# A change to a kernel

A Trainium2 kernel in raw Bass. Each change is traced through the code before it is run; then its result is given, and at the end why.

## The inputs

From the reference program:

~~~python
D_MODEL = 1024
BATCH = 1
SEQ = 2048
DEPTH = 1
D_MIX = 2 * D_MODEL
S5_WIDTH = D_MIX // 4
S5_GROUP = 16
S5_GROUPS = S5_WIDTH // S5_GROUP
S5_STATE = 64
S5_DT_MIN = 1e-3
S5_DT_MAX = 1e-1
SSD_HEADDIM = 64
SSD_WIDTH = 3 * D_MIX // 8
SSD_HEADS = SSD_WIDTH // SSD_HEADDIM
SSD_GROUPS = 2
SSD_STATE = 128
SSD_CONV = 4
SSD_CHUNK = 128
SSD_XBC = SSD_WIDTH + 2 * SSD_GROUPS * SSD_STATE
MLSTM_WIDTH = D_MIX - S5_WIDTH - SSD_WIDTH
MLSTM_HEADS = 6
MLSTM_VDIM = MLSTM_WIDTH // MLSTM_HEADS
MLSTM_QKDIM = MLSTM_VDIM // 2
MLSTM_QK = MLSTM_HEADS * MLSTM_QKDIM
MLSTM_CONV = 4
MLSTM_CHUNK = 64
D_FF = ((8 * D_MODEL // 3 + 255) // 256) * 256
NORM_EPS = 1e-6
IN_SPLIT_SIZES = (S5_WIDTH, SSD_WIDTH, SSD_XBC, SSD_HEADS, 2 * MLSTM_QK, MLSTM_WIDTH,
                  MLSTM_HEADS, MLSTM_HEADS, MLSTM_WIDTH)
D_IN = sum(IN_SPLIT_SIZES)
kernel_name = "hybrid_s5_ssd_mlstm_parallel_heads"
~~~

The reference program's inputs, by name, type and shape:

~~~text
x: float32 [1, 2048, 1024]
norm_pre_mix: float32 [1, 1024]
w_in: float32 [1, 1024, 4888]
s5_lambda_re: float32 [1, 32, 64]
s5_lambda_im: float32 [1, 32, 64]
s5_log_step: float32 [1, 32]
s5_b_re: float32 [1, 32, 64, 16]
s5_b_im: float32 [1, 32, 64, 16]
s5_c_re: float32 [1, 32, 16, 64]
s5_c_im: float32 [1, 32, 16, 64]
s5_d: float32 [1, 32, 16]
s5_w_glu: float32 [1, 512, 512]
s5_b_glu: float32 [1, 512]
ssd_conv_w: float32 [1, 4, 1280]
ssd_conv_b: float32 [1, 1280]
ssd_dt_bias: float32 [1, 12]
ssd_a_log: float32 [1, 12]
ssd_d: float32 [1, 12]
ssd_norm: float32 [1, 768]
mlstm_conv_w: float32 [1, 4, 768]
mlstm_conv_b: float32 [1, 768]
mlstm_b_i: float32 [1, 6]
mlstm_b_f: float32 [1, 6]
w_out: float32 [1, 2048, 1024]
norm_post_mix: float32 [1, 1024]
norm_pre_ffn: float32 [1, 1024]
w_gate: float32 [1, 1024, 2816]
w_up: float32 [1, 1024, 2816]
w_down: float32 [1, 2816, 1024]
norm_post_ffn: float32 [1, 1024]
~~~

## The kernel

This version passes the check below. Parts that the changes do not touch are left out, as marked.

~~~python
import math
from contextlib import ExitStack
import concourse.bass as bass
import numpy as np
from concourse import mybir
F32 = mybir.dt.float32
F32R = mybir.dt.float32r
ALU = mybir.AluOpType
ACT = mybir.ActivationFunctionType
ds = bass.ds
P = 128
T, D = 2048, 1024
KD = D // P
TT = T // P
NB = 512
# ... lines 16 to 19 left out
XW, HS, HD, NG, NS = 768, 12, 64, 2, 128
VW, HM, DK, DV = 768, 6, 64, 128
# ... lines 22 to 24 left out
UT, CT, CTT = 4, 16, 12
# ... lines 26 to 36 left out
    def sb(name, shape, dt=F32):
        return ctx.enter_context(nc.sbuf_tensor(name, shape, dt))
# ... lines 39 to 44 left out
def step(eng, ins, sem, value):
    ins.then_inc(sem, 1)
    eng.wait_ge(sem, value)
# ... lines 48 to 51 left out
class Chain:
    def __init__(self, eng, sem):
        self.eng, self.sem, self.base, self.k = eng, sem, 0, 0
# ... lines 55 to 60 left out
    def __call__(self, ins):
        self.k += 1
        step(self.eng, ins, self.sem, self.base + self.k)
# ... lines 64 to 72 left out
def phase_channels(nc, x_t, gain_pre, w_chan, conv_w, conv_b, ident, lam_re, lam_im, log_step, b_re, b_im, c_re, c_im, skip,
# ... lines 74 to 81 left out
    with ExitStack() as ctx:
        sb, ps, sem = scope(nc, ctx)
# ... lines 84 to 115 left out
        const_in, set_ok, act_chain, dve_chain = (sem("c_" + s) for s in ("const_in", "set_ok", "act_chain", "dve_chain"))
# ... lines 117 to 132 left out
        def _(sp):
# ... lines 134 to 141 left out
            def send_record(e, at, part, sent, made):
                sp.wait_ge(made, e + 1)
                width = part.shape[-1]
                sp.dma_start(rec_dram[2 * e:2 * e + 2, :, at:at + width].rearrange("q p m -> p q m"), part).then_inc(sent, 16)
# ... lines 146 to 183 left out
            def send_tok(c):
                m, q = divmod(c, BLK)
                if m < CTT:
# ... lines 187 to 220 left out
            for b in range(2):
                sp.wait_ge(tok_sent[b], 16 * CTT * BLK // 2)
        @block.scalar
        def _(act):
# ... lines 225 to 283 left out
            act.wait_ge(set_ok, 1)
# ... lines 285 to 317 left out
        def _(dve):
# ... lines 319 to 334 left out
            def taps(c):
                m, s = c // BLK, c % RING
                dve.wait_ge(evac_ok, BLK * FIRST + c + 1)
                if c >= RING:
                    if m - 1 < CTT:
# ... lines 340 to 350 left out
            def token_major(c):
                if c // BLK < CTT:
# ... lines 353 to 419 left out
            def rotations():
# ... lines 421 to 427 left out
                for part in (lo_t, hi_t):
                    chain(nc.vector.memset(part[:, :, 0, 0:1], 1.0))
                    chain(nc.vector.memset(part[:, :, 1, 0:1], 0.0))
                    for n in (1, 2, 4, 8):
                        c, s = (a.unsqueeze(2).to_broadcast([P, Q, n]) for a in now)
                        t = tmp.rearrange("p q n -> p (q n)")[:, 0:Q * n].rearrange("p (q n) -> p q n", q=Q)
                        product(part[:, :, 0, n:2 * n], part[:, :, 1, n:2 * n], c, s, part[:, :, 0, 0:n], part[:, :, 1, 0:n], t)
# ... lines 435 to 487 left out
            nc.vector.memset(ones[:], 1.0).then_inc(set_ok, 1)
# ... lines 489 to 516 left out
        def _(pe):
# ... lines 518 to 552 left out
            def transposes(c):
                if c // BLK < CTT:
# ... lines 555 to 558 left out
                        last = nc.tensor.transpose(tr_banks[:, c % 2, a * P:(a + 1) * P],
                                                   conv[:, c % RING, a * P:(a + 1) * P], ident_sb[:])
                    last.then_inc(tr_ok, 1)
            def setup(c):
                e, s = divmod(c, 8)
                if s == 2:
                    pe.wait_ge(w_ok, e + 1)
                    if e >= 1:
                        pe.wait_ge(wt_ok, e)
                        pe.wait_ge(kern_ok, e)
                    for q in range(2):
                        for r, w in enumerate((w_re, w_im)):
                            last = nc.tensor.transpose(wt_bank[:, (2 * q + r) * P:(2 * q + r + 1) * P],
                                                       w[:, q].rearrange("p h j -> p (h j)"), ident_sb[:])
                    last.then_inc(wt_tr, 1)
                elif s == 5:
                    pe.wait_ge(ca_ok, e + 1)
                    pe.wait_ge(wt_ok, e + 1)
                    for g in range(2):
                        lanes = slice(g * S5P, (g + 1) * S5P)
                        for q in range(2):
                            for r, b_in in enumerate((bbr, bbi)):
                                last = nc.tensor.matmul(k_banks[g][:, q, :],
                                                        b_in[lanes, 2 * e + q, :], ca[lanes, q, r, 0:J * S5H],
                                                        start=r == 0, stop=r == 1)
                    last.then_inc(k_mm, 1)
            pe.wait_ge(set_ok, 1)
            sums(0)
            pe.wait_ge(wlo_ok, 1)
            for q in range(BLK):
                first_products(q)
                if q + 1 < BLK:
                    sums(q + 1)
                products(1, q)
            pe.wait_ge(const_in, 64)
            for n in range(2, TILES):
                for q in range(BLK):
                    products(n, q)
                    c = BLK * (n - FIRST) + q
                    if c >= 2:
                        transposes(c - 2)
                    if c >= 0:
                        setup(c)
ROWS = 64
FR, IR = 32, 64
NBC = HS + HM
B_T, C_T, K_T, Q_T = (0, 1), (2, 6), 3, 7
X_C, B_C, K_C = 0, XW, XW + NG * NS + NS
HG = HS // NG
GW = HG * HD
HP = HM // 2
DA = DV + 1
NT = (XW + VW) // P
LOADS = 4
MH = 3
MASKED = (12, 15, 0, 3, 6, 9)
KM = DMIX // P
WG, WM = 4, 2
GK = XW // P
UNITS_T = 9
GROUPS_T = 5
SLOTS = BLK * UNITS_T * 4
def mixer_memory(nc):
    with ExitStack() as ctx:
        def sb(name, shape, dt=F32):
            return ctx.enter_context(nc.sbuf_tensor("m_" + name, shape, dt))
        tok_cols = sb("tok_cols", [P, TT, 4, ROWS])
        bc0, ch0, tk0, zo0 = sb("bc0", [P, NBC, P]), sb("ch0", [P, CT - CH0, P]), sb("tk0", [P, CTT * P]), sb("zo0", [P, XW + VW])
        ident_sb, mask, skip, gain = sb("ident", [P, P]), sb("mask", [P, P]), sb("skip", [P, HS]), sb("gain", [P, GK])
        decay, decay_m = sb("decay", [P, HS, TT]), sb("decay_m", [P, HP, TT])
        c_state = sb("c", [P, HP, DA])
        sb("pad_a", [P, 640])
        bc1, ch1 = sb("bc1", [P, NBC, P]), sb("ch1", [P, CT - CH0, P])
        c_old, den, stat = sb("c_old", [P, HP, DA]), sb("den", [P, 3, 2, HP]), sb("stat", [P, 4, NG])
# ... lines 633 to 649 stand in the diff
    w_raw = gate_rows[:, 0:WM * NB].rearrange("p (k m) -> p k m", k=WM)
    va = gate_rows[:, WM * NB:WM * NB + HM * DA].rearrange("p (h v) -> p h v", h=HM), va1
    AHEAD, AHEAD_MASK, AHEAD_EXP, AHEAD_W = 112, 124, 132, 116
    (expo_ok, mask_ok, xde_ok, xskip_ok, ve_ok, offs_ok) = (
        sem("m_" + n) for n in ("expo_ok", "mask_ok", "xde_ok", "xskip_ok", "ve_ok", "offs_ok"))
    (qk_mm, cb_mm, off_mm, diag_mm, state_mm, inter_mm, pv_mm, c_mm, tr_ok, acc_mm) = (
        sem("m_" + n) for n in ("qk_mm", "cb_mm", "off_mm", "diag_mm", "state_mm", "inter_mm", "pv_mm", "c_mm", "tr_ok",
                                "acc_mm"))
    (g_ok, gm_ok, off_read, diag_read, gated_ok, h_ok, inter_read, num_ok, c_ok, mean_ok, y_ok, ylo_ok) = (
        sem("m_" + n) for n in ("g_ok", "gm_ok", "off_read", "diag_read", "gated_ok", "h_ok", "inter_read",
                                "num_ok", "c_ok", "mean_ok", "y_ok", "ylo_ok"))
    (ssq_ok, yn_ok, yhi_ok, part_ok, whi_ok, wlo_ok) = (
        sem("m_" + n) for n in ("ssq_ok", "yn_ok", "yhi_ok", "part_ok", "whi_ok", "wlo_ok"))
    bc_in = sem("m_bc_in0"), sem("m_bc_in1")
    const_in, in_, w_in = sem("m_const_in"), (sem("m_in0"), sem("m_in1")), sem("m_w_in")
    y_sent, part_sent = (sem("m_y_sent0"), sem("m_y_sent1")), (sem("m_part_sent0"), sem("m_part_sent1"))
    dve_chain, act_chain, pool_chain, set_ok = (sem("m_" + s) for s in ("dve_chain", "act_chain", "pool_chain", "set_ok"))
    def split(slot, part):
        g, r = divmod(slot - AHEAD_W - 2, 4)
        if r == 0 and 0 <= g < NT // WM:
            part(g)
    def over(a, n):
        return a.unsqueeze(2).to_broadcast([P, a.shape[1], n])
    def col(c, k, first, n):
        return tok_cols[:, c, k, first:first + n]
    def col_eo(c, k):
        return col(c, k, FR, HM).rearrange("p (i e) -> p e i", e=2)
    def over_eo(a, n):
        return a.unsqueeze(3).to_broadcast([P, 2, HP, n])
    def sync(sp):
        def load_bc(c):
            b = c % 2
            if c >= 2:
                sp.wait_ge(pv_mm, c - 1)
            sp.dma_start(bc[b][:].rearrange("p r t -> p (r t)"),
                         rows_dram[c].rearrange("r t -> (r t)").partition_broadcast(P)).then_inc(bc_in[b], 16)
        def load_ch(c):
            if c >= 2:
                sp.wait_ge(c_mm, c - 1)
                sp.wait_ge(ve_ok, c - 1)
            sp.dma_start(ch[c % 2][:], conv_dram[CH0:CT, :, c * P:(c + 1) * P].rearrange("a p t -> p a t")).then_inc(in_[c % 2], 16)
        def load_va(c):
            sp.dma_start(va[c % 2][:, :, 0:DV], tokmaj_dram[c * P:(c + 1) * P, XW + VW:].rearrange("t (h v) -> t h v", h=HM)
                         ).then_inc(in_[c % 2], 16)
        def load_tk(c):
            sp.dma_start(tk[c % 2][:], tok_dram[c * P:(c + 1) * P, :]).then_inc(in_[c % 2], 16)
        def load_zo(c):
            if c >= 2:
                sp.wait_ge(y_ok, c - 1)
            sp.dma_start(zo[c % 2][:], tokmaj_dram[c * P:(c + 1) * P, 0:XW + VW]).then_inc(in_[c % 2], 16)
        def load_w(g):
            if g:
                sp.wait_ge(wlo_ok, g)
            sp.dma_start(w_raw, w_tiles[:, UT + WM * g:UT + WM * (g + 1), 0:NB]).then_inc(w_in, 16)
        def ahead(slot):
            if slot == AHEAD:
                blocks_done(sp)
                rows_ready(sp)
                tiles_sent(sp, BLK - 1)
                for dst, src in ((ident_sb[:], ident), (skip[:], ssd_skip.partition_broadcast(P)), (gain[:], norm_gain),
                                 (tok_cols[:].rearrange("p c k r -> p (c k r)"), tokc_dram.rearrange("p b n -> p (b n)")),
                                 (decay[:].rearrange("p h c -> p (h c)"),
                                  decay_dram[0:HS].rearrange("h c -> (h c)").partition_broadcast(P))):
                    sp.dma_start(dst, src).then_inc(const_in, 16)
                for e in range(2):
                    sp.dma_start(decay_m[e * DK:(e + 1) * DK],
                                 decay_dram[HS:NBC].rearrange("(i e) c -> e i c", e=2)[e].partition_broadcast(DK)
                                 ).then_inc(const_in, 16)
            elif slot == AHEAD + 2:
                load_bc(0)
                load_ch(0)
            elif slot == AHEAD + 4:
                load_tk(0)
                load_zo(0)
            elif slot == AHEAD + 6:
                sp.wait_ge(set_ok, 1)
                load_va(0)
            g, r = divmod(slot - AHEAD_W, 4)
            if r == 0 and 0 <= g < NT // WM:
# ... lines 729 to 734 stand in the diff
                if c == 1:
                    sp.wait_ge(set_ok, 2)
                load_va(c)
                load_tk(c)
                load_zo(c)
        return ahead, rest
    def scalar(act):
        chain = Chain(act, act_chain)
        def upper_w(g):
            act.wait_ge(w_in, 16 * (g + 1))
            if WM * g < GK:
                for k in range(WM * g, WM * (g + 1)):
                    ins = nc.scalar.activation(w_hi[:, k, :], w_raw[:, k % WM], ACT.Copy, scale=gain[:, k:k + 1])
            else:
                ins = nc.scalar.activation(w_hi[:, WM * g:WM * (g + 1), :], w_raw, ACT.Copy)
            ins.then_inc(whi_ok, 1)
        def exponentials(c, first, last):
            b = c % 2
            for h in range(first, last):
                if h % MH == 0:
                    act.wait_ge(mask_ok, NBC // MH * c + MASKED.index(h) + 1)
                bias = col(c, 1, h, 1) if h < HS else col(c, 0, FR + h - HS, 1)
                ins = nc.scalar.activation(bc[b][:, h, :], bc[b][:, h, :], ACT.Exp, bias=bias)
            ins.then_inc(expo_ok, 1)
        def squares(c):
            act.wait_ge(gated_ok, c + 1)
            for g in range(NG):
                ins = nc.scalar.activation(sq[:], y[:, c % 2, g * GW:(g + 1) * GW], ACT.Square,
                                           accum_out=stat[:, 0, g:g + 1])
                if g < NG - 1:
                    chain(ins)
                else:
                    step(act, ins, ssq_ok, c + 1)
        def norm(c):
            act.wait_ge(mean_ok, c + 1)
            chain(nc.scalar.activation(stat[:, 2, :], stat[:, 1, :], ACT.Ln))
            chain(nc.scalar.activation(stat[:, 3, :], stat[:, 2, :], ACT.Exp, scale=-0.5))
            for g in range(NG):
                at = y[:, c % 2, g * GW:(g + 1) * GW]
                ins = nc.scalar.activation(at, at, ACT.Copy, scale=stat[:, 3, g:g + 1])
            ins.then_inc(yn_ok, 1)
        def upper_y(c, n):
            act.wait_ge(tr_ok, 3 * c + n + 1)
            if n == 0 and c >= 2:
                act.wait_ge(acc_mm, c - 1)
                act.wait_ge(y_sent[c % 2], 32 * (c // 2))
            nc.scalar.activation(y_hi[:, c % 2, 4 * n:4 * n + 4, :].rearrange("p a t -> p (a t)"), tr_bank[:],
                                 ACT.Copy).then_inc(yhi_ok, 1)
        def send_y(c):
            act.wait_ge(yhi_ok, 3 * (c + 1))
            act.wait_ge(ylo_ok, 3 * (c + 1))
            for dst, src in ((yhi_dram, y_hi), (ylo_dram, y_lo)):
                act.dma_start(dst[c, :, UT:, :], src[:, c % 2].bitcast(F32)).then_inc(y_sent[c % 2], 16)
        def partial(c):
            act.wait_ge(acc_mm, c + 1)
            if c >= 2:
                act.wait_ge(part_sent[c % 2], 16 * (c // 2))
            step(act, nc.scalar.activation(part[:, c % 2], acc[:, c % 2], ACT.Copy), part_ok, c + 1)
            act.dma_start(first_dram[c * P:(c + 1) * P, :], part[:, c % 2]).then_inc(part_sent[c % 2], 16)
        def ahead(slot):
            if slot == AHEAD + 5:
                act.wait_ge(const_in, 16 * 7)
            split(slot, upper_w)
            if slot == AHEAD_EXP:
                nc.scalar.preload_act_table_set("natural_log_exp_and_others")
                exponentials(0, HS, NBC)
            elif slot == AHEAD_EXP + 1:
                exponentials(0, 0, HG)
            elif slot == AHEAD_EXP + 2:
                exponentials(0, HG, HS)
        def rest():
            nc.scalar.preload_act_table_set("natural_log_exp_and_others")
            tokens_done(act)
            for c in range(TT + 2):
                if 1 <= c <= TT:
                    upper_y(c - 1, 0)
                    upper_y(c - 1, 1)
                if c + 1 < TT:
# ... lines 813 to 818 stand in the diff
                    exponentials(c + 1, 0, HG)
                if c < TT:
                    norm(c)
                if c + 1 < TT:
                    exponentials(c + 1, HG, HS)
                if 1 <= c <= TT:
                    send_y(c - 1)
                if c >= 2:
                    partial(c - 2)
            for b in range(2):
                act.wait_ge(y_sent[b], 32 * TT // 2)
                act.wait_ge(part_sent[b], 16 * TT // 2)
        return ahead, rest
    def gpsimd(pool):
        def masked(c):
            pool.wait_ge(bc_in[c % 2], (c // 2 + 1) * 16)
            for h in MASKED:
                part = bc[c % 2][:, h:h + MH]
                nc.gpsimd.tensor_tensor(part, part, mask[:].unsqueeze(1).to_broadcast([P, MH, P]), ALU.add
                                        ).then_inc(mask_ok, 1)
        def products(c):
            b = c % 2
            x = tk[b][:, X_C:X_C + XW].rearrange("p (h d) -> p h d", h=HS)
            pool.wait_ge(in_[b], (c // 2 + 1) * 16 * LOADS)
            if c >= 1:
                pool.wait_ge(state_mm, c)
            nc.gpsimd.tensor_tensor(xde[:], x, over(col(c, 3, 0, HS), HD), ALU.mult).then_inc(xde_ok, 1)
            if c >= 1:
                pool.wait_ge(offs_ok, c)
            step(pool, nc.gpsimd.tensor_tensor(xskip[:], x, over(skip[:], HD), ALU.mult), xskip_ok, c + 1)
        def ahead(slot):
            if slot == AHEAD + 3:
                blocks_done(pool)
                step(pool, nc.gpsimd.memset(mask[:], 0.0), pool_chain, 1)
                step(pool, nc.gpsimd.affine_select(out=mask[:], in_=mask[:], compare_op=ALU.is_ge, fill=-1e30, base=0,
                                                   pattern=[[1, P]], channel_multiplier=-1), pool_chain, 2)
                nc.gpsimd.memset(va[0][:, :, DV:DA], 1.0).then_inc(set_ok, 1)
            elif slot == AHEAD_MASK:
                pool.wait_ge(const_in, 16 * 7)
# ... lines 858 to 866 stand in the diff
                    pool.wait_ge(c_mm, c)
                nc.gpsimd.tensor_tensor(ve[:], va[c % 2][:], over(col(c, 2, FR, HM), DA), ALU.mult).then_inc(ve_ok, 1)
                if c + 1 < TT:
                    masked(c + 1)
        return ahead, rest
    def vector(dve):
        chain = Chain(dve, dve_chain)
        tt, stt = nc.vector.tensor_tensor, nc.vector.scalar_tensor_tensor
        mul, add = ALU.mult, ALU.add
        def lower_w(g):
            dve.wait_ge(whi_ok, g + 1)
            if WM * g < GK:
                for k in range(WM * g, WM * (g + 1)):
                    ins = stt(w_lo[:, k, :], w_raw[:, k % WM], gain[:, k:k + 1], w_hi[:, k, :].bitcast(F32),
                              mul, ALU.subtract)
            else:
                ins = tt(w_lo[:, WM * g:WM * (g + 1), :], w_raw, w_hi[:, WM * g:WM * (g + 1), :].bitcast(F32),
                         ALU.subtract)
            ins.then_inc(wlo_ok, 1)
        def lower_y(c, n):
            dve.wait_ge(yhi_ok, 3 * c + n + 1)
            at = y_hi[:, c % 2, 4 * n:4 * n + 4, :].rearrange("p a t -> p (a t)")
            tt(y_lo[:, c % 2, 4 * n:4 * n + 4, :].rearrange("p a t -> p (a t)"), tr_bank[:], at.bitcast(F32),
               ALU.subtract).then_inc(ylo_ok, 1)
        def ahead(slot):
            if slot == AHEAD + 4:
                blocks_done(dve)
                nc.vector.memset(c_state[:], 0.0).then_inc(c_ok, 1)
            elif slot == AHEAD + 5:
                dve.wait_ge(const_in, 16 * 7)
            split(slot, lower_w)
        def rest():
            tokens_done(dve)
            nc.vector.memset(h_state[:], 0.0).then_inc(h_ok, 1)
            dve.wait_ge(h_ok, 1)
            dve.wait_ge(c_ok, 1)
            for c in range(TT + 1):
                b = c % 2
                if c == TT:
                    for n in range(3):
                        lower_y(c - 1, n)
                    break
                dve.wait_ge(in_[b], (c // 2 + 1) * 16 * LOADS)
                dve.wait_ge(qk_mm, c + 1)
                dve.wait_ge(expo_ok, 3 * c + 1)
                for e in range(2):
                    g = bc[b][:, HS + e:NBC:2, :]
                    stt(g, g, DK ** -0.5, bank_x[:, e, 0:HP * P].rearrange("p (i t) -> p i t", i=HP), mul, mul
                        ).then_inc(gm_ok, 1)
                dve.wait_ge(cb_mm, c + 1)
                for g in range(NG):
                    dve.wait_ge(expo_ok, 3 * c + 2 + g)
                    e = bc[b][:, g * HG:(g + 1) * HG, :]
                    tt(e, e, bank_y[:, 0, g * P:(g + 1) * P].unsqueeze(1).to_broadcast([P, HG, P]), mul).then_inc(g_ok, 1)
                chain(tt(h_old[:], h_state[:], decay[:, :, c:c + 1].to_broadcast([P, HS, HD]), mul))
                chain(tt(c_old[:], c_state[:], decay_m[:, :, c:c + 1].to_broadcast([P, HP, DA]), mul))
                dve.wait_ge(off_mm, c + 1)
                if c >= 1:
                    dve.wait_ge(diag_read, c)
                o4 = off[:].rearrange("p (g h) d -> p g h d", g=NG)
                f4 = col(c, 2, 0, HS).rearrange("p (g h) -> p g h", g=NG).unsqueeze(3).to_broadcast([P, NG, HG, HD])
                tt(o4, bank_x[:, :, 0:GW].rearrange("p g (h d) -> p g h d", h=HG), f4, mul).then_inc(off_read, 1)
                if c >= 1:
                    lower_y(c - 1, 0)
                dve.wait_ge(diag_mm, c + 1)
# ... lines 932 to 937 stand in the diff
                if c >= 1:
                    lower_y(c - 1, 1)
                dve.wait_ge(state_mm, c + 1)
                step(dve, tt(h_state[:].rearrange("p (g h) d -> p g (h d)", g=NG),
                             h_old[:].rearrange("p (g h) d -> p g (h d)", g=NG), bank_x[:, :, 0:GW], add), h_ok, c + 2)
                dve.wait_ge(inter_mm, c + 1)
                step(dve, tt(inter[:], bank_y[:, :, 0:HP * DA].rearrange("p e (i v) -> p e i v", i=HP),
                             over_eo(col_eo(c, 1), DA), mul), inter_read, c + 1)
                if c >= 1:
                    lower_y(c - 1, 2)
                dve.wait_ge(pv_mm, c + 1)
                step(dve, tt(num[:], bank_x[:, :, 0:HP * DA].rearrange("p e (i v) -> p e i v", i=HP), inter[:], add),
                     num_ok, c + 1)
                dve.wait_ge(ssq_ok, c + 1)
                nc.vector.tensor_scalar(stat[:, 1, :], stat[:, 0, :], 1.0 / GW, EPS, mul, add).then_inc(mean_ok, 1)
                dve.wait_ge(c_mm, c + 1)
                step(dve, tt(c_state[:], c_old[:], bank_y[:, 0, 0:HP * DA].rearrange("p (i v) -> p i v", i=HP), add),
                     c_ok, c + 2)
                d = num[:, :, :, DV]
                chain(stt(den[:, 0], d, -1.0, d, mul, ALU.max))
                chain(tt(den[:, 1], den[:, 0], col_eo(c, 3), ALU.max))
                chain(nc.vector.reciprocal(den[:, 2], den[:, 1]))
                for h in range(HM):
                    e, i = h % 2, h // 2
                    at = slice(XW + h * DV, XW + (h + 1) * DV)
                    ins = stt(y[:, b, at], num[:, e, i, 0:DV], den[:, 2, e, i:i + 1], zo[b][:, at], mul, mul)
                    if h < HM - 1:
                        chain(ins)
                    else:
                        step(dve, ins, y_ok, c + 1)
        return ahead, rest
    def tensor(pe):
        mm = nc.tensor.matmul
        def project(c, first, last):
            if c < 0:
                return
            if first == 0:
                pe.wait_ge(ylo_ok, 3 * (c + 1))
                if c >= 2:
                    pe.wait_ge(part_ok, c - 1)
            for k in range(first, last):
                pe.wait_ge(wlo_ok, k // WM + 1)
                for j, (a, w) in enumerate(((y_hi, w_hi), (y_lo, w_hi), (y_hi, w_lo))):
                    ins = mm(acc[:, c % 2, :], a[:, c % 2, k, :], w[:, k, :], start=k == 0 and j == 0,
                             stop=k == NT - 1 and j == 2)
            if last == NT:
                ins.then_inc(acc_mm, 1)
        def transposes(c, n):
            if c < 0:
                return
            if n == 0:
                pe.wait_ge(yn_ok, c + 1)
            elif n == 1:
                pe.wait_ge(y_ok, c + 1)
            if c or n:
                pe.wait_ge(ylo_ok, 3 * c + n)
            for a in range(4):
                t = n * 4 + a
                last = nc.tensor.transpose(tr_bank[:, a * P:(a + 1) * P], y[:, c % 2, t * P:(t + 1) * P], ident_sb[:])
            last.then_inc(tr_ok, 1)
        def rest():
            banks_free(pe)
            pe.wait_ge(const_in, 16 * 7)
            for c in range(TT):
                b = c % 2
                pe.wait_ge(in_[b], (c // 2 + 1) * 16 * LOADS)
                if c >= 1:
                    pe.wait_ge(num_ok, c)
                for i in range(HP):
                    for e in range(2):
                        rows = slice(e * DK, (e + 1) * DK)
                        last = mm(bank_x[:, e, i * P:(i + 1) * P], ch[b][rows, K_T + i, :], ch[b][rows, Q_T + i, :],
                                  start=True, stop=True)
                last.then_inc(qk_mm, 1)
# ... lines 1012 to 1041 left out
                for i in range(HP):
                    for e in range(2):
                        rows = slice(e * DK, (e + 1) * DK)
                        last = mm(bank_y[:, e, i * DA:(i + 1) * DA], ch[b][rows, Q_T + i, :], c_state[rows, i, :],
# ... lines 1046 to 1050 left out
                for h in range(HM):
                    e, i = h % 2, h // 2
                    last = mm(bank_x[:, e, i * DA:(i + 1) * DA], bc[b][:, HS + h, :], va[b][:, h, :], start=True, stop=True)
# ... lines 1054 to 1057 left out
                for h in range(HM):
                    e, i = h % 2, h // 2
                    last = mm(bank_y[e * DK:(e + 1) * DK, 0, i * DA:(i + 1) * DA], tk[b][:, K_C + h * DK:K_C + (h + 1) * DK],
# ... lines 1061 to 1069 left out
def phase_tokens(nc, w_tok, h_hi, h_lo, gate_rows, rho, rec_dram, kern_dram, u_dram, g_dram, gate_bias, gate_sign, gate_log, ident,
# ... lines 1071 to 1075 left out
    PARTS = (((ACT.Silu, 0, 0, NB),),
             ((ACT.Silu, 0, NB, NB // 2), (ACT.Copy, NB // 2, XW + VW + NB, NB // 2)),
             ((ACT.Copy, 0, XW + VW, NB),),
             ((ACT.Sigmoid, 0, XW, NB),),
             ((ACT.Sigmoid, 0, XW + NB, NB // 2),))
    GATE_STEP = 9
    S5_SLOT, S5_STEP = 40, 3
    GLU_SLOT, GLU_STEP = 98, 12
    CH = NB // P
    with ExitStack() as ctx:
        sb, ps, sem = scope(nc, ctx)
        raw = sb("t_raw", [P, 4 * NB])
        w_hi, w_lo = sb("t_w_hi", [P, 2, 4 * NB], F32R), sb("t_w_lo", [P, 2, 4 * NB], F32R)
        out = sb("t_out", [P, 2, NB])
        arena = sb("t_arena", [P, 6784])
        ident_sb, bg = sb("t_ident", [P, P]), sb("t_bg", [P, UT])
        bias, sign, alog, neg_a = sb("t_bias", [P, 1]), sb("t_sign", [ROWS, 1]), sb("t_log", [ROWS, 1]), sb("t_neg_a", [ROWS, 1])
        ends, m_ends = sb("t_ends", [ROWS, TT + 1]), sb("t_m_ends", [ROWS, TT + 1])
        m_prev, decay = sb("t_m_prev", [ROWS, TT]), sb("t_decay", [ROWS, TT])
        banks = ps("t_banks", [P, 4, NB])
        side = ps("t_side", [P, 4, NB])
        def at(first, size):
            return arena[:, first:first + size]
        x, e_, u, lnu, sp_, cum, mask, run_max, col_c, col_d = (at(NB * i, NB)[0:ROWS] for i in range(10))
        beta, col_b = e_, u
        tokc = at(NB * 10, 2 * NB)
        g_banks = side[:, 0:2].rearrange("p b n -> p (b n)").rearrange("p (c k r) -> p c k r", c=CH, k=4)
        rec = at(0, 2 * REC).rearrange("p (b m) -> p b m", b=2)
        kern = at(2 * REC, 4 * P).rearrange("p (b g m) -> p b g m", b=2, g=2)
        xs = at(2624, 2 * NB).rearrange("p (b g c) -> p b g c", b=2, g=2)
        prod = at(3648, 4 * NCH).rearrange("p (r c) -> p r c", r=4)
        rot = at(4672, 2 * NCH).rearrange("p (r c) -> p r c", r=2)
        before = at(5184, 4 * NCH).rearrange("p (b r c) -> p b r c", b=2, r=2)
        ys = at(6208, NB).rearrange("p (g c) -> p g c", g=2)
        in_bank = side[:, 0:2].rearrange("p b (r c) -> p b r c", r=2)
        out_bank = side[:, 2:4, 0:NCH]
        wg = at(0, UT * S5W).rearrange("p (k m) -> p k m", k=UT)
        g = at(2048, UT * NB).rearrange("p (k t) -> p k t", k=UT)
        gate = at(4096, NB)
        y_lo, y_hi = ([at(4608 + (2 * i + j) * NB, NB) for i in range(2)] for j in range(2))
        glu_bank = side[:, 0:2]
        whi_ok, wlo_ok, unit_mm, tile_mm, evac_ok = (
            sem("t_" + s) for s in ("whi_ok", "wlo_ok", "unit_mm", "tile_mm", "evac_ok"))
        raw_in = sem("t_raw_in0"), sem("t_raw_in1")
        out_sent = (sem("t_out_sent0"), sem("t_out_sent1"))
        const_in, dve_chain, act_chain = sem("t_const_in"), sem("t_dve_chain"), sem("t_act_chain")
        neg_a_ok, abs_ok, exp_ok, one_plus_ok, ln_ok, args_ok, factors_ok, cols_ok, tr_ok, tokc_ok = (
            sem("t_" + s) for s in ("neg_a_ok", "abs_ok", "exp_ok", "one_plus_ok", "ln_ok", "args_ok", "factors_ok", "cols_ok",
                                    "tr_ok", "tokc_ok"))
        rows_sent, tokc_sent, decay_sent = sem("t_rows_sent"), sem("t_tokc_sent"), sem("t_decay_sent")
        in_mm, prod_ok, before_ok, out_mm, gelu_ok = (
            sem("t_" + s) for s in ("in_mm", "prod_ok", "before_ok", "out_mm", "gelu_ok"))
        s5_in, y_sent = (sem("t_s5_in0"), sem("t_s5_in1")), sem("t_y_sent")
        wg_in, g_in, glu_mm, gate_ok, y_ok, yhi_ok, ylo_ok = (
            sem("t_" + s) for s in ("wg_in", "g_in", "glu_mm", "gate_ok", "y_ok", "yhi_ok", "ylo_ok"))
        part_sent = sem("t_part_sent0"), sem("t_part_sent1")
        block = ctx.enter_context(nc.Block())
        f, s_ = slice(FR, FR + HM), slice(0, HS)
        def chunks(a):
            return a.rearrange("p (c t) -> p c t", t=P)
        def wide(a, n):
            return a.unsqueeze(2).to_broadcast([n, CH, P])
        def group(unit):
            b, i = divmod(unit, UNITS_T)
            return (b * GROUPS_T + i // 2) if i % 2 or i == UNITS_T - 1 else None
        def finished(eng, unit):
            n = group(unit)
            if n is None:
                eng.wait_ge(unit_mm, sum(group(v) is None for v in range(unit + 1)))
            else:
                eng.wait_ge(tile_mm, QT * (n + 1))
        def sends(e):
            before_e = [n for n in range(e) if n % 2 == e % 2]
            return sum(len(PARTS[n // QT % GROUPS_T]) for n in before_e)
        def s5_step(slot):
            q, r = divmod(slot - S5_SLOT, S5_STEP)
            return q if r == 0 and 0 <= q <= Q else None
        def glu_step(slot):
            b, r = divmod(slot - GLU_SLOT, GLU_STEP)
            return UT * b + r // 2 if 0 <= b < BLK and r % 2 == 0 and r < 2 * UT else None
        TILES_T = QT * GROUPS_T
        def blocks_done(eng):
# ... lines 1158 to 1163 stand in the diff
                eng.wait_ge(part_sent[b], 32 * UT * BLK // 2)
        def rows_ready(eng):
            eng.wait_ge(rows_sent, 32 * BLK)
            eng.wait_ge(tokc_sent, 16 * BLK)
            eng.wait_ge(decay_sent, 32)
        def tiles_sent(eng, blocks):
            for b in range(2):
                eng.wait_ge(out_sent[b], 16 * sends(TILES_T * blocks + b))
        def banks_free(pe):
            pe.wait_ge(evac_ok, TILES_T * BLK)
            pe.wait_ge(gelu_ok, Q)
            pe.wait_ge(gate_ok, UT * BLK)
# ... lines 1176 to 1182 stand in the diff
            def load(unit, half):
                cols = slice(half * 2 * NB, (half + 1) * 2 * NB)
                if unit:
                    sp.wait_ge(wlo_ok, 2 * (unit - 1) + half + 1)
                sp.dma_start(raw[:, cols], w_tok[unit % UNITS_T, :, cols]).then_inc(raw_in[half], 16)
            def gates(slot):
                c, r = divmod(slot, GATE_STEP)
                if c < BLK and r == 6:
                    sp.wait_ge(args_ok, c + 1)
                    tiles = slice(CH * c, CH * (c + 1))
                    sp.dma_start(rows_dram[tiles, 0:HS, :].rearrange("c r t -> r c t"), chunks(cum[s_, :])).then_inc(rows_sent, 16)
                    sp.dma_start(rows_dram[tiles, HS:NBC, :].rearrange("c r t -> r c t"), chunks(lnu[f, :])).then_inc(rows_sent, 16)
                elif 1 <= c <= BLK and r == 0:
                    sp.wait_ge(tokc_ok, 2 * c)
                    sp.dma_start(tokc_dram[:, c - 1], tokc).then_inc(tokc_sent, 16)
                    if c == BLK:
                        sp.dma_start(decay_dram[0:HS, :], decay[s_, :]).then_inc(decay_sent, 16)
                        sp.dma_start(decay_dram[HS:NBC, :], decay[f, :]).then_inc(decay_sent, 16)
            def load_s5(q):
                if q == 0:
                    sp.wait_ge(tr_ok, BLK)
                    sp.wait_ge(rows_sent, 32 * BLK)
                elif q >= 2:
                    sp.wait_ge(out_mm, q - 1)
                sp.dma_start(rec[:, q % 2], rec_dram[q]).then_inc(s5_in[q % 2], 16)
                sp.dma_start(kern[:, q % 2], kern_dram[2 * q:2 * q + 2].rearrange("g p m -> p g m")).then_inc(s5_in[q % 2], 16)
                sp.dma_start(xs[:, q % 2], u_dram[2 * q * S5H:2 * (q + 1) * S5H].rearrange("(g h) j c -> (h j) g c", g=2)
                             ).then_inc(s5_in[q % 2], 16)
            def load_glu():
                sp.wait_ge(out_mm, Q)
                sp.dma_start(wg, w_glu).then_inc(wg_in, 16)
            def load_g(b, ks):
                if b == 0:
                    sp.wait_ge(y_sent, 16 * J * Q)
                else:
                    sp.wait_ge(glu_mm, UT * b)
                    sp.wait_ge(y_ok, UT * (b - 1) + ks[-1] + 1)
                for k in ks:
                    sp.dma_start(g[:, k].rearrange("p (j c) -> p j c", j=J),
                                 g_dram[:, k * P:(k + 1) * P, b * NB // J:(b + 1) * NB // J].rearrange("j p c -> p j c")
                                 ).then_inc(g_in, 16)
            def send_y(n):
                b, m = divmod(n, UT)
                sp.wait_ge(yhi_ok, n + 1)
                sp.wait_ge(ylo_ok, n + 1)
                for dst, part in ((yhi_dram, y_hi[n % 2]), (ylo_dram, y_lo[n % 2])):
                    sp.dma_start(dst[QT * b:QT * (b + 1), :, m, :].rearrange("n p t -> p n t"), chunks(part)).then_inc(part_sent[n % 2], 16)
            load(0, 0)
            load(0, 1)
            for dst, src in ((bias[:], gate_bias), (sign[:], gate_sign), (alog[:], gate_log), (ident_sb[:], ident), (bg[:], b_glu)):
                sp.dma_start(dst, src).then_inc(const_in, 16)
            load(1, 0)
            load(1, 1)
            for unit in range(UNITS):
                for t in range(4):
                    if t < 2 and unit + 2 < UNITS:
                        load(unit + 2, t)
                    slot = 4 * unit + t
                    gates(slot)
                    if slot == GATE_STEP * BLK:
                        load_s5(0)
                        load_s5(1)
                    q = s5_step(slot)
                    if q is not None and 1 <= q < Q - 1:
                        load_s5(q + 1)
                    if q == Q:
                        load_glu()
                    if slot == GLU_SLOT - 6:
                        load_g(0, range(UT))
                    n = glu_step(slot - 2)
                    if n is not None:
                        reload = n % UT == UT - 1 and n + 1 < UT * BLK
                        if reload:
                            load_g(n // UT + 1, range(UT - 1))
# ... lines 1257 to 1366 left out
        def _(dve):
# ... lines 1368 to 1376 left out
            def gates(slot):
# ... lines 1378 to 1405 left out
                elif r == 1:
                    chain(ts(u[f, :], gate_rows[IR:IR + HM, cols], bias[IR:IR + HM, :], None, add))
# ... lines 1408 to 1414 left out
                elif r == 3:
                    end, m_end = chunks(cum)[:, :, P - 1], chunks(run_max[f, :])[:, :, P - 1]
                    chain(tt(chunks(x[f, :]), wide(m_prev[f, tiles], HM), chunks(run_max[f, :]), sub))
# ... lines 1418 to 1420 left out
                    chain(tt(chunks(col_c[f, :]), chunks(sp_[f, :]), wide(m_end, HM), sub))
# ... lines 1422 to 1570 left out
        sb, ps, sem = scope(nc, ctx)
# ... lines 1572 to 1791 left out
def phase_ffn(nc, w_gu, w_dn, gain_post, hq_dram, sop_dram, top_dram, x1_dram, out):
    out_tiles = out[0].rearrange("(n p) d -> n p d", p=P)
    HALF = 2 * NB
    with ExitStack() as ctx:
# ... lines 1796 to 1804 left out
        def sb(name, shape, dt=F32):
            return ctx.enter_context(nc.sbuf_tensor(name, shape, dt))
# ... lines 1807 to 1828 left out
        def staging(b, s, half):
            area = s % 3 if b == 0 else 0
            part = (h_raw[:, half], snap[:, 2 + half].rearrange("p g n -> p (g n)"),
                    a[:, 2 * half:2 * half + 2].rearrange("p a n -> p (a n)"))[area]
            count = s // 3 + 1 if b == 0 else 3 + s + 1
            return part, 2 * area + half, 16 * count
# ... lines 1835 to 1840 left out
        def _(sp):
# ... lines 1842 to 1846 left out
            def load_h(b, s):
                for half in range(2):
                    part, i, _ = staging(b, s, half)
# ... lines 1850 to 1855 left out
                    sp.dma_start(part, src).then_inc(h_in[i], 16)
# ... lines 1857 to 1951 left out
        def _(act):
            chain = Chain(act, act_chain)
            def upper_h(b, s):
                for half in range(2):
                    part, i, value = staging(b, s, half)
# ... lines 1957 to 1959 left out
                    nc.scalar.activation(bop[:, s, 0, 2 * half:2 * half + 2, :].rearrange("p k t -> p (k t)"), part, ACT.Copy
# ... lines 1961 to 2026 left out
            for t in range(STEPS * UPS + 1):
# ... lines 2028 to 2034 left out
                for part in range(STEPS):
                    if t == STEPS * (FU - 1) + (1, 3, 4, 6, 7, 9, 10)[part]:
                        upper_h(1, part)
# ... lines 2038 to 2063 left out
        def _(dve):
            chain = Chain(dve, dve_chain)
            tt, stt, sub, add = nc.vector.tensor_tensor, nc.vector.scalar_tensor_tensor, ALU.subtract, ALU.add
            def lower_h(b, s):
                for half in range(2):
                    part, _, _ = staging(b, s, half)
                    dve.wait_ge(hhi_ok, 2 * (STEPS * b + s) + half + 1)
                    ks = slice(2 * half, 2 * half + 2)
                    tt(bop[:, s, 1, ks, :].rearrange("p k t -> p (k t)"), part,
# ... lines 2073 to 2174 left out
            for t in range(STEPS * UPS + 1):
# ... lines 2176 to 2190 left out
                for part in range(STEPS):
                    if t == STEPS * (FU - 1) + (1, 3, 4, 6, 7, 9, 10)[part]:
                        lower_h(1, part)
# ... lines 2194 to 2283 left out
def layer(nc, x, x_t, w_chan, w_tok, conv_w, conv_b, gate_bias, gate_sign, gate_log, ident, gain_pre,
# ... lines 2285 to 2291 left out
    conv_dram, tok_dram = dram("conv", [CT, P, T]), dram("tok", [T, CTT * P])
    tokmaj_dram = dram("tokmaj", [T, XW + 2 * VW])
# ... lines 2294 to 2297 left out
    with ExitStack() as gates:
        gate_rows = gates.enter_context(nc.sbuf_tensor("gate_rows", [P, T], F32))
# ... lines 2300 to 2311 left out
def laid_out(I):
# ... lines 2313 to 2328 left out
    def padded(shape, **parts):
        a = np.zeros(shape, np.float32)
        for part, at in ((parts["dt"], 0), (parts["f"], FR), (parts["i"], IR)):
            a[..., at:at + part.shape[-1]] = part
# ... lines 2333 to 2337 left out
    edges = np.cumsum([0, S5W, XW, XW + 2 * NG * NS, HS, 2 * HM * DK, VW, HM, HM, VW])
    u, z, xbc, dt, qk, v, i_, f_, o_ = (p["w_in"][:, a:b] for a, b in zip(edges, edges[1:]))
    def conv_order(ssd, mlstm):
        split, half = XW + (NG + 1) * NS, HM * DK
# ... lines 2342 to 2385 left out
~~~

## The check

Each version is built for the chip and then run in the instruction-level simulator with its race detector on. The run must end, and the outputs must be finite and agree with the reference within bounds. A version can fail by a data race, a semaphore race, a deadlock, NaN or inf, wrong values, a read of memory that it has not written, or a refusal by the build. The simulator fills memory that was never written with NaN and refuses most reads of bytes that still belong to an earlier tile.

## Change 1, to the kernel above

~~~diff
--- before.py
+++ after.py
@@ -633,17 +633,17 @@
         sb("pad_b", [P, 88])
         w_hi, w_lo = sb("w_hi", [P, NT, NB], F32R), sb("w_lo", [P, NT, NB], F32R)
         y_hi, y_lo = sb("y_hi", [P, 2, NT, P], F32R), sb("y_lo", [P, 2, NT, P], F32R)
-        y, part = sb("y", [P, 2, XW + VW]), sb("part", [P, 2, NB])
-        tk1, zo1, va1 = sb("tk1", [P, CTT * P]), sb("zo1", [P, XW + VW]), sb("va1", [P, HM, DA])
         xde, xskip, off, h_state, h_old = (sb(s, [P, HS, HD]) for s in ("xde", "xskip", "off", "h", "h_old"))
         ve, sq = sb("ve", [P, HM, DA]), sb("sq", [P, GW], mybir.dt.bfloat16)
         inter, num = sb("inter", [P, 2, HP, DA]), sb("num", [P, 2, HP, DA])
+        y, part = sb("y", [P, 2, XW + VW]), sb("part", [P, 2, NB])
+        tk1, zo1, va1 = sb("tk1", [P, CTT * P]), sb("zo1", [P, XW + VW]), sb("va1", [P, HM, DA])
         bc, ch, tk, zo = (bc0, bc1), (ch0, ch1), (tk0, tk1), (zo0, zo1)
     return (tok_cols, bc, ch, ident_sb, mask, skip, gain, decay, decay_m, c_state, den, stat, y, part, tk, zo, va1,
             xde, xskip, off, h_state, h_old, c_old, y_hi, ve, sq, w_hi, w_lo, y_lo, inter, num)
 def mixers(nc, sem, memory, bank_x, bank_y, tr_bank, acc, gate_rows, rows_dram, decay_dram, tokc_dram, conv_dram, tok_dram,
            tokmaj_dram, ssd_skip, norm_gain, ident, w_out, yhi_dram, ylo_dram, first_dram,
-           blocks_done, tokens_done, rows_ready, tiles_sent, banks_free):
+           blocks_done, tokens_done, stores_done, rows_ready, tiles_sent, banks_free):
     (tok_cols, bc, ch, ident_sb, mask, skip, gain, decay, decay_m, c_state, den, stat, y, part, tk, zo, va1,
      xde, xskip, off, h_state, h_old, c_old, y_hi, ve, sq, w_hi, w_lo, y_lo, inter, num) = memory
     w_tiles = w_out.rearrange("(k p) m -> p k m", p=P)
@@ -729,6 +729,7 @@
                 load_w(g)
         def rest():
             tokens_done(sp)
+            stores_done(sp)
             for c in range(1, TT):
                 load_bc(c)
                 load_ch(c)
@@ -813,6 +814,8 @@
                     exponentials(c + 1, HS, NBC)
                 if 1 <= c <= TT:
                     upper_y(c - 1, 2)
+                if c == 0:
+                    stores_done(act)
                 if c < TT:
                     squares(c)
                 if c + 1 < TT:
@@ -858,9 +861,11 @@
                 masked(0)
         def rest():
             tokens_done(pool)
-            nc.gpsimd.memset(va[1][:, :, DV:DA], 1.0).then_inc(set_ok, 1)
             for c in range(TT):
                 products(c)
+                if c == 0:
+                    stores_done(pool)
+                    nc.gpsimd.memset(va[1][:, :, DV:DA], 1.0).then_inc(set_ok, 1)
                 pool.wait_ge(off_read, c + 1)
                 nc.gpsimd.tensor_tensor(off[:], off[:], xskip[:], ALU.add).then_inc(offs_ok, 1)
                 if c >= 1:
@@ -932,6 +937,8 @@
                 dve.wait_ge(offs_ok, c + 1)
                 if c >= 2:
                     dve.wait_ge(tr_ok, 3 * (c - 1))
+                if c == 0:
+                    stores_done(dve)
                 yg = y[:, b, 0:XW].rearrange("p (g m) -> p g m", g=NG)
                 step(dve, tt(yg, bank_y[:, :, 0:GW], off[:].rearrange("p (g h) d -> p g (h d)", g=NG), add), diag_read, c + 1)
                 tt(y[:, b, 0:XW], y[:, b, 0:XW], zo[b][:, 0:XW], mul).then_inc(gated_ok, 1)
@@ -1158,6 +1165,7 @@
             eng.wait_ge(tile_mm, TILES_T * (BLK - 1))
         def tokens_done(eng):
             eng.wait_ge(tile_mm, TILES_T * BLK)
+        def stores_done(eng):
             eng.wait_ge(evac_ok, TILES_T * BLK)
             tiles_sent(eng, BLK)
             for b in range(2):
@@ -1176,7 +1184,7 @@
         m_sync, m_scalar, m_gpsimd, m_vector, m_tensor = mixers(
             nc, sem, memory, side[:, 2:4], side[:, 0:2], banks[:, 0], banks[:, 1:3], gate_rows, rows_dram, decay_dram, tokc_dram,
             conv_dram, tok_dram, tokmaj_dram, ssd_skip, norm_gain, ident, w_out, yhi_dram, ylo_dram, first_dram,
-            blocks_done, tokens_done, rows_ready, tiles_sent, banks_free)
+            blocks_done, tokens_done, stores_done, rows_ready, tiles_sent, banks_free)
         @block.sync
         def _(sp):
             mixers_ahead, mixers_rest = m_sync(sp)
~~~

### Trace

1. The diff, hunk by hunk.
 - mixer_memory: `y, part` and `tk1, zo1, va1` move behind `xde, xskip, off, h, h_old, ve, sq, inter, num`. Names, shapes and the return tuple stay.
 - Signature and call of `mixers`: `stores_done` is added after `tokens_done` in both.
 - sync rest: `stores_done(sp)` directly after `tokens_done(sp)`.
 - scalar rest: `stores_done(act)` at c == 0, before `squares(0)`.
 - gpsimd rest: the memset of `va[1]` and its `set_ok` increment move behind `products(0)`, with `stores_done(pool)` before them.
 - vector rest: `stores_done(dve)` at c == 0, before the first write of `y`.
 - `tokens_done` keeps only `tile_mm >= TILES_T * BLK`. `stores_done` takes the waits on `evac_ok`, `out_sent` and `part_sent`.

2. Addresses of the mixer tensors, in floats per partition from the first one. `tok_cols` 4096, `bc0` 18*128 = 2304, `tk0` and `zo0` 1536 each, `ident` and `mask` 128 each. `ch0` has 1280 if CH0 is 6: the index `Q_T + 2` = 9 needs ten tiles, but CH0's line is left out. With the small tensors the sum up to `c` is about 11656, and `pad_a` takes it past 12288. `bc1`, `ch1`, `c_old`, `den`, `stat` and `pad_b` end at about 16384. `w_hi` and `w_lo` (6144 each) end at 28672, `y_hi` at 31744, `y_lo` at 34816.
 The old tail was `y` to 37888, `part` to 38912, `tk1` to 40448, `zo1` to 41984, `va1` to about 42760, then the scratch tensors to about 49112.
 The new tail is five tensors of 768 to 38656, `ve` to 39432, `sq` (384 bf16 = 192 floats) to 39624, `inter` to 40400, `num` to 41176, `y` to 44248, `part` to 45272, `tk1` to 46808, `zo1` to 48344, `va1` to about 49120. The total is unchanged, so space is not a question.

3. What lies beneath. The pads fit `h_hi` and `h_lo` at 8*2048 = 16384 floats each, stored by block, from the same base; their allocation lines are left out, so this is inferred from the sizes. The token tensors then follow at 32768: `raw` to 34816, `t_w_hi` (2*2048) to 38912, `t_w_lo` to 43008, `out` to 44032, `arena` to 50816. The scratch tensors, 34816 to 41176, lie wholly in `t_w_hi` and `t_w_lo`, 1832 floats short of `out`. `y[1]` crosses `out` and reaches `arena`; `part`, `tk1`, `zo1` and `va1` lie in `arena`.

4. Is `tile_mm` alone enough for `t_w_hi` and `t_w_lo`? Their readers are the tensor matmuls and the split of raw weights that precedes them. `group(unit)` for the last unit, i = 8, is 4*5 + 4 = 24, and `finished` waits for QT*25 at that unit. T gives 16 tiles over BLK = 4 blocks, so QT = 4, TILES_T = 20, and 80 or more means that every group has finished. Matmuls start and complete in program order (the Trainium skill, on TensorE), so the 80th increment also covers the units counted on `unit_mm`. The splits fed those matmuls and are finished too. Block 3 of `h_hi` and `h_lo` is free by the same count.

5. gpsimd, c = 0. `pool.wait_ge(in_[b], (c // 2 + 1) * 16 * LOADS)` is 64, met by the four loads issued ahead. `xde` and `xskip` then write 34816 to 36352, inside `t_w_hi`: covered by `tokens_done(pool)`. The memset of `va[1]` hits arena offsets of about 4312 to 5088, where `gate` and the GLU `y_lo`/`y_hi` stand. `stores_done(pool)` is directly before it and waits for `part_sent` in full, so those sources have been read. `off` and `ve` follow.

6. Does the later `set_ok` deadlock or race? sync waits `set_ok >= 2` at c == 1 before `load_va(1)`. The pool's path to the increment is `in_[0]` plus token-phase semaphores; nothing there needs a load of chunk 1. The first increment came from the pool at slot AHEAD + 3, much earlier on the same strict FIFO queue, so the value 2 has one meaning. Readers of `va[1]` come behind `in_[1] >= 64`, which needs `load_va(1)` and hence the memset. No race is found here.

7. vector, before its new wait. `h_state` is written at 36352+768 = 37120 to 37888, `h_old` up to 38656, `off` at 36352 to 37120: all in `t_w_hi`. `c_old` is in `h_hi` block 3. `bc[0]` is older memory that the ahead part already uses. `tokens_done(dve)` covers them. The first write of `y` is `yg`, after `stores_done(dve)`; `inter`, `num`, `den` and `stat[:, 1]` come later still. At c = 1, `y[1]` crosses `out` from 43008, long after that wait. `lower_y(0, ...)` writes `y_lo` over `raw` at c = 1, also after it.

8. scalar, before its new wait. At c = 0 `upper_y` is skipped, since it needs 1 <= c. `exponentials(1, HS, NBC)` writes `bc1`, from about 12296, in `h_hi` block 3. It waits on `mask_ok`, incremented after `bc_in[1]`, so the load has landed. `squares(0)` writes `sq` and `stat` after the new wait. `y_hi`, `part` and the stores of `yhi_dram` and `first_dram` all come at c >= 1.

9. Could that scalar order deadlock? Exponentials(1) need `masked(1)`, at the end of pool's c = 0. Pool needs `off_read` 1 from vector, which needs `off_mm` 1 and the ahead exponentials. Vector then stops at `stores_done(dve)`, whose semaphores come from token-phase work. Before the change every rest waited for the same values at its start, so no increment for them could lie behind a rest. The cycle does not exist.

10. sync keeps the full set at its start, so `tk1`, `zo1`, `va1`, `bc1` and `ch1` are loaded only with arena and `out` free, and `tokmaj_dram` for c >= 1 is read after all `out_sent` counts. Chunk 0 uses the unchanged ahead waits.

11. PSUM: can an engine now touch a bank early? `rest` in tensor still begins with `banks_free(pe)`: `evac_ok` 80, `gelu_ok` Q, `gate_ok` 16. Vector's first PSUM read waits for `qk_mm` 1, behind that. Scalar and vector write no PSUM in the mixers. No bank collision opens.

12. Names: `stores_done` is defined before the `mixers` call, and its use of `tiles_sent` is resolved at call time. Positional order matches in call and signature. No operand changes shape or memory. Any `tokens_done` caller in left-out lines cannot be judged.

13. Weighing. Every write now preceded only by `tile_mm` falls on matmul operands, and each tensor laid over `out` or `arena` is first written behind `stores_done` on its own engine. The riskiest new access is the pool's write of `xde` over `t_w_hi` while stores are in flight; `eng.wait_ge(tile_mm, TILES_T * BLK)` closes it. The remaining doubt is the allocation base, inferred from sizes. The forecast is a pass.

Verdict before the run: it passes the check (chance of passing: 89 in 100).

### Result

The version passed the check. It also gave the right result on a Trainium2 chip.

## Why change 1 passed

A near version failed with a data race:

~~~text
RaceCondition: Single-core race (core 0)
WRITE(m_va1) without proper synchronization with prior op READ(t_arena) that updates t_part_sent0 to 256, but this WRITE only waited on t_part_sent0 >= 224 since its last clear or decrement (84 increments before that are not counted). The prior op is SDMA packets on HWDGE queue of SP (qSPDynamicHW) engines 0,1,2,3,4,5,6,7,8,9,10,11,12,13,14,15 (#436 on engine 0).
[cut]
~~~

From that version to this one:

~~~diff
--- before.py
+++ after.py
@@ -862,7 +862,9 @@
         def rest():
             tokens_done(pool)
-            nc.gpsimd.memset(va[1][:, :, DV:DA], 1.0).then_inc(set_ok, 1)
             for c in range(TT):
                 products(c)
+                if c == 0:
+                    stores_done(pool)
+                    nc.gpsimd.memset(va[1][:, :, DV:DA], 1.0).then_inc(set_ok, 1)
                 pool.wait_ge(off_read, c + 1)
                 nc.gpsimd.tensor_tensor(off[:], off[:], xskip[:], ALU.add).then_inc(offs_ok, 1)
~~~

`va1` now lies over `t_arena`, whose `y_lo`/`y_hi` parts are DMA sources in the token phase's `send_y`. The reduced `tokens_done(pool)` waits only for `tile_mm`, which counts matmuls and does not cover the last of those stores.

The easiest place to break was therefore the pool's memset of `va[1][:, :, DV:DA]`. `stores_done(pool)`, directly before it, keeps it right. It includes `eng.wait_ge(part_sent[b], 32 * UT * BLK // 2)`, which is 256.

The near version ran the memset straight after `tokens_done(pool)`. Its message names exactly that pair: WRITE(m_va1) against an SP-queue READ(t_arena) that raises `t_part_sent0` to 256, with only 224 waited for. The deciding rule, from the message and a skill page on DMA, is that only the full completion count shows that a DMA has finished.

`products(0)` may stay ahead of the wait. `xde` and `xskip` lie over `t_w_hi`, whose matmul readers are finished at `tile_mm` 80. Moving the `set_ok` increment behind `products(0)` closes no cycle, because that call needs only chunk 0's four loads (64) and token-phase progress.

On the vector engine `stores_done(dve)` precedes the first write of `y`. On the scalar engine `stores_done(act)` precedes all writes of `part`. sync waits at the start of its rest.

The trace in hindsight. The forecast was right. Steps 3 and 5 decided it: `va1` over `arena`, and `stores_done(pool)` before the memset.

Step 4 is false: "is 4*5 + 4 = 24" and "waits for QT*25". The last unit has b = 3, so the group is 3*5 + 4 = 19 and the wait is 4*20 = 80.

Step 5 is false in naming `y_hi`: offsets 4312 to 5088 meet `gate` and `y_lo[0]` (4608 to 5120), while `y_hi[0]` starts at 5120.

Step 9 is false: "every rest waited for the same values at its start". The tensor rest began with `banks_free(pe)`.

Steps 2 and 3 inferred CH0 and the allocation base. The near message confirms that `m_va1` overlaps `t_arena`, though not the exact offsets.

To carry over. When one wait is split into an early part for matmul progress and a later part for stores, and buffers are moved, map each early write to the old buffer beneath it. A wait on the writing engine for that DMA's full completion count orders a write over a DMA source behind it.
